# A change to a kernel

A Trainium2 kernel in raw Bass. Each change is traced through the code before it is run; then its result is given, and at the end why.

## The inputs

From the reference program:

~~~python
D_MODEL = 1024
BATCH = 1
SEQ = 256
DEPTH = 2
CHUNK = 64
Q_BLOCK = 128
N_A_LAYERS = DEPTH // 2
MLA_HEADS = 8
QK_NOPE = 128
QK_ROPE = 64
V_HEAD = 128
Q_LORA = 384
KV_LORA = 256
ROPE_BASE = 10000.0
SB_HEADS = 8
SB_HEAD = 128
D_FF = 2816
N_EXPERTS = 8
TOP_K = 2
D_FF_EXPERT = 2816
EPS = 1e-6
kernel_name = "yoco_mla_stickbreaking_moe_trunk"
_drawn_inputs = setup_inputs
def setup_inputs(seed: int = 0) -> dict:
    key = jax.random.key(seed)
    keys = iter(jax.random.split(key, 64))
    f32 = jnp.float32
    def w(shape, fan_in):
        return jax.random.normal(next(keys), shape, f32) * (fan_in ** -0.5)
    def g(n):
        return 1.0 + 0.01 * jax.random.normal(next(keys), (n,), f32)
    d = {}
    d["x"] = jax.random.normal(next(keys), (BATCH, SEQ, D_MODEL), f32)
    offsets = jax.random.randint(next(keys), (BATCH, 1), 0, 4096, dtype=jnp.int32)
    d["positions"] = offsets + jnp.arange(SEQ, dtype=jnp.int32)[None, :]
    def add_mla(i):
        d[f"attn_norm_{i}"] = g(D_MODEL)
        d[f"mla_w_down_{i}"] = w((D_MODEL, Q_LORA + KV_LORA + QK_ROPE), D_MODEL)
        d[f"mla_q_norm_{i}"] = g(Q_LORA)
        d[f"mla_w_uq_{i}"] = w((Q_LORA, MLA_HEADS * (QK_NOPE + QK_ROPE)), Q_LORA)
        d[f"mla_kv_norm_{i}"] = g(KV_LORA)
        d[f"mla_w_ukv_{i}"] = w((KV_LORA, MLA_HEADS * (QK_NOPE + V_HEAD)), KV_LORA)
        d[f"mla_w_o_{i}"] = w((MLA_HEADS * V_HEAD, D_MODEL), MLA_HEADS * V_HEAD)
    def add_sb(i):
        d[f"attn_norm_{i}"] = g(D_MODEL)
        d[f"sb_w_q_{i}"] = w((D_MODEL, SB_HEADS * SB_HEAD), D_MODEL)
        d[f"sb_w_o_{i}"] = w((SB_HEADS * SB_HEAD, D_MODEL), SB_HEADS * SB_HEAD)
    def add_dense(i):
        d[f"ffn_norm_{i}"] = g(D_MODEL)
        d[f"ffn_w_gate_up_{i}"] = w((D_MODEL, 2 * D_FF), D_MODEL)
        d[f"ffn_w_down_{i}"] = w((D_FF, D_MODEL), D_FF)
    def add_moe(i):
        d[f"ffn_norm_{i}"] = g(D_MODEL)
        d[f"moe_router_{i}"] = w((D_MODEL, N_EXPERTS), D_MODEL)
        d[f"moe_w_gate_up_{i}"] = w((N_EXPERTS, D_MODEL, 2 * D_FF_EXPERT), D_MODEL)
        d[f"moe_w_down_{i}"] = w((N_EXPERTS, D_FF_EXPERT, D_MODEL), D_FF_EXPERT)
    add_mla(0); add_dense(0)
    add_mla(1); add_moe(1)
    d["kv_shared_norm"] = g(D_MODEL)
    d["kv_shared_w"] = w((D_MODEL, 2 * SB_HEADS * SB_HEAD), D_MODEL)
    add_sb(2); add_dense(2)
    add_sb(3); add_moe(3)
    d["final_norm"] = g(D_MODEL)
    return d
def setup_inputs(seed=0):
    import zlib
    import numpy as np
    out = dict(_drawn_inputs(seed))
    spreads = {}
    factors = {'attn_norm_0': 3.372,
     'mla_q_norm_0': 8.0,
     'mla_kv_norm_0': 8.0,
     'ffn_norm_0': 3.881,
     'attn_norm_1': 8.0,
     'ffn_norm_1': 4.006,
     'kv_shared_norm': 7.728,
     'final_norm': 5.741}
    for name, (base, spread) in spreads.items():
        noise = np.random.default_rng([zlib.crc32(name.encode()), seed]).standard_normal(out[name].shape)
        drawn = base * np.exp(spread * noise) if base else spread * noise
        out[name] = __import__('jax').numpy.asarray(drawn.astype(out[name].dtype))
    for name, factor in factors.items():
        out[name] = (out[name] * factor).astype(out[name].dtype)
    return out
~~~

## The kernel

This version passes the check below. Parts that the changes do not touch are left out, as marked.

~~~python
import numpy as np
from contextlib import ExitStack
import concourse.bass as bass
from concourse import mybir
F32 = mybir.dt.float32
F32R = mybir.dt.float32r
I32 = mybir.dt.int32
ALU = mybir.AluOpType
ACT = mybir.ActivationFunctionType
AX = mybir.AxisListType.X
P = 128
SEQ, D = 256, 1024
TC = SEQ // P
KD = D // P
# ... lines 15 to 20 left out
N_EXP = 8
# ... lines 22 to 30 left out
NG = FF // GW
# ... lines 32 to 36 left out
GA = 6
# ... lines 38 to 46 left out
PAIRS = N_EXP - NS
OVF = 6
FIRST_OVF = 2 * PAIRS
ITEMS = FIRST_OVF + OVF
# ... lines 51 to 72 left out
def pieces(x, j):
    at, w = 2048 + 512 * (j - 4), sub_width(j)
    return [(place + at - c, k, a) for place, k, a, c, n in segments(x) if c <= at and at + w <= c + n]
# ... lines 76 to 79 left out
    if j == SUB - 1:
        return [t[:, b * P:(b + 1) * P] for b in range(w // P)]
    v = t.rearrange("p (u q n) -> p u n q", n=2, q=P)
    return [v[:, b // 2, b % 2, :] for b in range(w // P)]
def small_place(f):
    if f < 16:
        return f // 8 * 8 + 2 * (f % 4) + f % 8 // 4
    return 16 + 2 * (f % 2) + (f - 16) // 2 if f < 20 else f
G_ATTN0, G_Q, G_KV, G_FFN0, G_KVSH, G_ATTN1, G_FFN1, G_ALL = 0, 8, 11, 13, 21, 29, 37, 45
def half_width(h):
    return DOWN if h < H_UQ else 4 * QH if h < H_UKV else HALF
def gain_of(h):
    for first, last, g, chunks in ((H_UQ, H_UKV, G_Q, 3), (H_UKV, H_WO, G_KV, 2),
                                   (H_SBK, H_SBQ, G_KVSH, KD), (H_SBQ, H_SBV, G_ATTN1, KD), (H_SBV, H_SBO, G_KVSH, KD)):
        if first <= h < last:
            return g + (h - first) % chunks
    return None
def build(nc, t, out):
    with ExitStack() as ctx:
        def sb(name, shape, dt=F32):
            return ctx.enter_context(nc.sbuf_tensor(name, shape, dt))
        def sem(name):
            return ctx.enter_context(nc.semaphore(name))
        raw = sb("raw", [P, RAW, 2 * HALF])
        whi = sb("whi", [P, RING, HALF], F32R)
        wlo = sb("wlo", [P, RING, HALF], F32R)
        h = sb("h", [P, TC, D])
        xhi = sb("xhi", [P, KD, SEQ], F32R)
        xlo = sb("xlo", [P, KD, SEQ], F32R)
        ident = sb("ident", [P, P])
        ones = sb("ones", [P, P])
        before = sb("before", [P, P])
        iota = sb("iota", [P, P])
        gcol = sb("gcol", [P, G_ALL])
        ss = sb("ss", [P, 5, TC])
        ms = sb("ms", [P, 5, TC])
        rstd = sb("rstd", [P, 5, TC])
        minus_half = sb("minus_half", [P, 4])
        rb = sb("rb", [P, SEQ])
        ident_r = sb("ident_r", [P, P], F32R)
        hide_r = sb("hide_r", [P, P], F32R)
        one = sb("one", [P, 1])
        table_scratch = sb("table_scratch", [P, 1])
        router = sb("router", [P, KD, N_EXP])
        pm_tab = sb("pm_tab", [P, ITEMS, 2, TC])
        g_tab = sb("g_tab", [P, ITEMS, TC])
        item_expert = sb("item_expert", [P, ITEMS], I32)
        final_i = sb("final_i", [P, 1], I32)
        pm = sb("pm", [P, 2, TC])
        gt = sb("gt", [P, TC])
        def over(*specs):
            with ExitStack() as e:
                return [e.enter_context(nc.sbuf_tensor(n, s, d)) for n, s, d in specs]
        kT, qT, v, qrT, krT, chi, clo = over(
            ("kT", [P, HEADS, SEQ], F32), ("qT", [P, HEADS, SEQ], F32), ("v", [P, TC, D], F32),
            ("qrT", [P, 4, SEQ], F32), ("krT", [P, 2, SEQ], F32),
            ("chi", [P, CC, SEQ], F32R), ("clo", [P, CC, SEQ], F32R))
        squares_out_0, cn, _, rot, rt, kr, _, prob, probT, hide, grow = over(
            ("squares_out_0", [P, TC, D], F32), ("cn", [P, TC, Q_LORA + KV_LORA], F32), ("gap0", [P, 768], F32),
            ("rot", [P, TC, HEADS, ROPE], F32), ("rt", [P, 2, HEADS, ROPE // 2], F32),
            ("kr", [P, TC, 2 * ROPE], F32),
            ("gap1", [P, 6 * SEQ + 256], F32), ("prob", [P, 2, 384], F32), ("probT", [P, 2, 384], F32),
            ("hide", [P, P], F32), ("grow", [P, P], F32))
        diag, = over(("diag", [P, TC, P], F32))
        _, ang, ang_k, cos, sin, invf, posi, posf, mx, nmx, rs, rr, css, cfac, qscale, half_mask, half_mask_r = over(
            ("gap2", [P, 6 * 1024 + 1536 + 2560], F32), ("ang", [P, TC, 32], F32), ("ang_k", [P, TC, 32], F32),
            ("cos", [P, TC, 32], F32), ("sin", [P, TC, 32], F32), ("invf", [P, 32], F32),
            ("posi", [P, TC], I32), ("posf", [P, TC], F32),
            ("mx", [P, HEADS, 2], F32), ("nmx", [P, HEADS, 2], F32), ("rs", [P, HEADS, 2], F32),
            ("rr", [P, HEADS, 2], F32), ("css", [P, 2, TC], F32), ("cfac", [P, 2, TC], F32),
            ("qscale", [P, 2, TC], F32), ("half_mask", [P, P], F32), ("half_mask_r", [P, P], F32R))
        hhi, hlo, xm, gu, sel, selT, xs, selN = over(
            ("hhi", [P, 2 * GA, SEQ], F32R), ("hlo", [P, 2 * GA, SEQ], F32R),
            ("xm", [P, TC, D], F32), ("gu", [P, 2, TC, GW], F32), ("sel", [P, TC, P], F32),
            ("selT", [P, SEQ], F32R), ("xs", [P, KD, SMALL], F32), ("selN", [P, SEQ], F32R))
        hT, ys = over(("hT", [P, FC * SMALL], F32), ("ys", [P, 512], F32))
        gbc = gu[:, :, :, :].rearrange("p a c g -> p (a c g)")
        gm = gu[:, :, :, :].rearrange("p a c g -> p a (c g)")
        ehi = hhi[:, :, :].rearrange("p c t -> p (c t)").rearrange("p (c t) -> p c t", t=P)
        elo = hlo[:, :, :].rearrange("p c t -> p (c t)").rearrange("p (c t) -> p c t", t=P)
        skT, sqT, sv, sp, neg_ones, neg_from = over(
            ("skT", [P, HEADS, SEQ], F32), ("sqT", [P, HEADS, SEQ], F32), ("sv", [P, TC, D], F32),
# ... lines 162 to 168 stand in the diff
                ("rt_oh", [P, ITEMS, N_EXP], F32), ("rt_prod", [P, ITEMS, N_EXP], F32),
                ("rt_m1", [P, TC], F32), ("rt_m2", [P, TC], F32),
                ("rt_den", [P, TC], F32), ("rt_best", [P, TC], F32), ("rt_rank", [P, N_EXP], F32),
                ("rt_cnt", [P, N_EXP], F32), ("rt_tf", [P, ITEMS], F32),
                ("rt_better", [P, TC], F32), ("rt_first_msk", [P, TC], F32), ("rt_first_pos", [P, TC], F32))[1:]
        xr, router_w, lgT, collect = over(
            ("xr", [P, KD, SEQ], F32), ("rt_router_w", [P, KD, 32], F32), ("rt_lgT", [P, SEQ], F32), ("rt_collect", [P, N_EXP], F32))
        yout, yg = over(("yout", [P, TC, D], F32), ("yg", [P, TC, D], F32))
        ps = ctx.enter_context(nc.psum_tensor("ps", [P, 8, 512], F32))
        landed = [sem(f"landed{i}") for i in range(RAW)]
        hi_made = sem("hi_made")
        lo_made = sem("lo_made")
        used = sem("used")
        gain0_in = sem("gain0_in")
        small_in = sem("small_in")
        pos_in = sem("pos_in")
        x_in = [sem(f"x_in{n}") for n in range(2)]
        h_ready = [None] + [sem(f"h_ready{n}") for n in range(1, 5)]
        consts = sem("consts")
        pool_step = sem("pool_step")
        dve_step = sem("dve_step")
        act_step = sem("act_step")
        ss_ready = [sem(f"ss_ready{n}") for n in range(5)]
        rstd_ready = [sem(f"rstd_ready{n}") for n in range(5)]
        rb_diag, rb_mm, rb_ready = sem("rb_diag"), sem("rb_mm"), sem("rb_ready")
        xm_ready = sem("xm_ready")
        TRS = 4
        x_tr = [sem(f"x_tr{n}") for n in range(TRS)]
        xhi_ready = [sem(f"xhi_ready{n}") for n in range(TRS)]
        xlo_ready = [sem(f"xlo_ready{n}") for n in range(TRS - 1)]
        g_tr, g_ready = sem("g_tr"), sem("g_ready")
        rc_ready, sin_ready, ident_ready = sem("rc_ready"), sem("sin_ready"), sem("ident_ready")
        c_ss, cfac_ready, cq_ready, ckv_ready, kr_scaled, kr_ready, kr_tr, krT_ready = (
            sem(n) for n in ("c_ss", "cfac_ready", "cq_ready", "ckv_ready", "kr_scaled", "kr_ready", "kr_tr", "krT_ready"))
        c_tr, chi_ready, clo_ready = sem("c_tr"), sem("chi_ready"), sem("clo_ready")
        qn_done, qT_ready, kn_done, kT_ready = sem("qn_done"), sem("qT_ready"), sem("kn_done"), sem("kT_ready")
        krT_zero, suffix_ready = sem("krT_zero"), sem("suffix_ready")
        rot_done = sem("rot_done")
        rot_ready, v_ready, rot_tr, qrT_ready = sem("rot_ready"), [sem(f"v_ready{c}") for c in range(TC)], sem("rot_tr"), sem("qrT_ready")
        s_done, max_done, exp_done, pn_ready = sem("s_done"), sem("max_done"), sem("exp_done"), sem("pn_ready")
        pt_done, probT_ready, o_done, o_hi, o_lo = (sem(n) for n in ("pt_done", "probT_ready", "o_done", "o_hi", "o_lo"))
        skT_ready, sv_ready, sqT_ready = sem("skT_ready"), [sem(f"sv_ready{c}") for c in range(TC)], sem("sqT_ready")
        z_done, ln_done, sp_ready, c_done, a_ready = (
            sem(n) for n in ("z_done", "ln_done", "sp_ready", "c_done", "a_ready"))
        so_done, so_hi, so_lo, sv_half = sem("so_done"), sem("so_hi"), sem("so_lo"), sem("sv_half")
        silu_done = [sem(f"silu_done{n}") for n in range(3)]
        gated = [sem(f"gated{n}") for n in range(3)]
        gu_tr = [sem(f"gu_tr{n}") for n in range(3)]
        h_hi = [sem(f"h_hi{n}") for n in range(3)]
        h_lo = [sem(f"h_lo{n}") for n in range(3)]
        lg_done, gap_ready, gap_exp = (sem(n) for n in ("lg_done", "gap_ready", "gap_exp"))
        msk_ready, pos_done, items_ready = sem("msk_ready"), sem("pos_done"), sem("items_ready")
        router_ready, so_half, counted, tables_ready, wo_half = (
            sem(n) for n in ("router_ready", "so_half", "counted", "tables_ready", "wo_half"))
        pm_ready, sel_ready, gathered, xe_hi, xe_lo = (sem(n) for n in ("pm_ready", "sel_ready", "gathered", "xe_hi", "xe_lo"))
        sel_tr, selT_ready, y_hi, y_lo, scattered, gt_ready = (sem(n) for n in ("sel_tr", "selT_ready", "y_hi", "y_lo", "scattered", "gt_ready"))
        gbc_in, yg_ready, stored = sem("gbc_in"), sem("yg_ready"), sem("stored")
        y_ready = [sem(f"y_ready{c}") for c in range(TC)]
        small_used, small_silu, small_gated, small_tr, hT_ready, xs_ready, ys_ready = (
            sem(n) for n in ("small_used", "small_silu", "small_gated", "small_tr", "hT_ready", "xs_ready", "ys_ready"))
        even_done, selN_ready = sem("even_done"), sem("selN_ready")
        block = ctx.enter_context(nc.Block())
        def raw_half(hh):
            return raw[:, (hh // 2) % RAW, (hh % 2) * HALF:(hh % 2) * HALF + half_width(hh)]
        def w_hi(hh):
            return whi[:, hh % RING, :]
        def w_lo(hh):
            return wlo[:, hh % RING, :]
        def bank_gu(x, c, par):
            return 2 * par + c
        def bank_tr(x, par):
            return 4 + par
        def bank_out(x, c, n):
            return 6 + n if c == 0 else n
        def parity(x, j):
            return (j + 1) % 2 if x == 1 else j % 2
        X_BANKS = [(0, 1, 2, 3), (2, 3, 4, 5), (0, 2, 1, 3), (6, 7, 0, 1)]
        LG_BANKS = (5, 3)
        LAST_TR = 5
        FFN = [(GA, 2, H_FFN), (NG - GA, 2, H_FFN_B)]
        def moe_landed(x, g):
            slot = (U_MOE + x) % RAW
            of_slot = [n for n in range(FU) if (U_MOE + n) % RAW == slot]
            a_unit = 32 * sum(u % RAW == slot for u in range(U_MOE))
            within = 16 * sum(transfers(n) for n in of_slot if n <= x)
            return landed[slot], g * (16 * sum(transfers(n) for n in of_slot)) + a_unit + within
        def unit_raw(x):
            return raw[:, (U_MOE + x) % RAW, :]
        def unit_split(t, x):
            r = (H_MOE + 2 * x) % RING
            return t[:, r:r + 2, :].rearrange("p a w -> p (a w)")
        @block.sync
        def _(sp_eng):
# ... lines 262 to 280 left out
            def item_unit(x, w_gu, w_dn):
                u = U_MOE + x
                if x < GU:
                    for place, k, a, c, n in segments(x):
                        sp_eng.dma_start(raw[:, u % RAW, place:place + n], w_gu[k * P:(k + 1) * P, a * FF + c:a * FF + c + n]
# ... lines 286 to 337 left out
            order = list(range(2 * GA)) + [2 * NG + n for n in range(GA)] + \
                list(range(2 * GA, 2 * NG)) + [2 * NG + n for n in range(GA, NG)]
            for n, x_unit in enumerate(order):
# ... lines 341 to 348 left out
            def at(t):
                return expert(sp_eng.value_load(item_expert[0:1, bass.ds(t, 1)], min_val=0, max_val=N_EXP - 1))
# ... lines 351 to 366 left out
        def _(pool):
# ... lines 368 to 413 left out
            for r, value in enumerate(ORDER[0:FIRST_OVF]):
                last = nc.gpsimd.memset(order[:, r:r + 1], float(value))
# ... lines 416 to 424 left out
            def rows8(a):
                return a.unsqueeze(1).to_broadcast([P, N_EXP, N_EXP])
            def of_rows(a, n):
                return a.unsqueeze(1).to_broadcast([P, n, N_EXP])
            pool.wait_ge(counted, 2)
            step(G.tensor_scalar(key[:, :], cnt[:, :], float(N_EXP), None, ALU.mult))
            step(G.tensor_tensor(key[:, :], key[:, :], iota[:, 0:N_EXP], ALU.add))
            step(G.memset(key[:, 0:1], -1.0))
            compare(less[:, :, :], rows8(key[:, :]), key[:, :].unsqueeze(2).to_broadcast([P, N_EXP, N_EXP]), ALU.is_lt)
            step(sum8(place[:, :].unsqueeze(2), lambda a, b: less[:, :, a:b]))
            step(G.tensor_scalar(cap2[:, :], place[:, :], 0.5, None, ALU.is_gt))
            step(G.tensor_scalar(wide[:, :], place[:, :], NS + 0.5, None, ALU.is_gt))
            step(G.tensor_tensor(wide[:, :], wide[:, :], cap2[:, :], ALU.subtract))
            step(G.tensor_scalar(wide[:, :], wide[:, :], 1.0, None, ALU.add))
            step(G.tensor_scalar(cap[:, :], wide[:, :], -float(P - SMALL), -float(SMALL), ALU.mult, ALU.add))
            step(G.tensor_tensor(ovf[:, :], cnt[:, :], cap[:, :], ALU.add))
            step(G.tensor_scalar(ovf[:, :], ovf[:, :], 0.0, None, ALU.is_gt))
            step(G.tensor_tensor(wide[:, :], wide[:, :], ovf[:, :], ALU.mult))
            step(G.tensor_tensor(cap2[:, :], ovf[:, :], wide[:, :], ALU.subtract))
# ... lines 444 to 450 left out
            running(csum, wide, key)
            running(csum2, cap2, key)
            n_wide, n_narrow = csum[:, N_EXP - 1:N_EXP], csum2[:, N_EXP - 1:N_EXP]
            step(G.tensor_scalar(extra[:, 0:1], n_wide, 1.0, None, ALU.min))
            step(G.tensor_scalar(extra[:, 1:2], n_narrow, 0.5, None, ALU.is_gt))
            step(G.tensor_scalar(extra[:, 2:3], n_narrow, 2.5, None, ALU.is_gt))
            step(G.tensor_tensor(extra[:, 1:2], extra[:, 1:2], extra[:, 2:3], ALU.add))
            step(G.tensor_scalar(extra[:, 1:2], extra[:, 1:2], n_wide, None, ALU.max))
            step(G.tensor_scalar(cap2[:, :], csum2[:, :], extra[:, 0:1], None, ALU.mult))
            step(G.tensor_tensor(cap2[:, :], cap2[:, :], csum2[:, :], ALU.add))
            step(G.tensor_tensor(extra[:, 2:3], n_narrow, extra[:, 0:1], ALU.mult))
            step(G.tensor_scalar(extra[:, 2:3], extra[:, 2:3], extra[:, 1:2], None, ALU.max))
            step(G.tensor_scalar(csum[:, :], csum[:, :], 2.0, -1.0, ALU.mult, ALU.add))
            step(G.tensor_tensor(csum[:, :], csum[:, :], cap2[:, :], ALU.subtract))
            step(G.tensor_tensor(csum[:, :], csum[:, :], wide[:, :], ALU.mult))
            step(G.tensor_tensor(csum[:, :], csum[:, :], cap2[:, :], ALU.add))
            compare(oh[:, 0:FIRST_OVF, :], of_rows(place[:, :], FIRST_OVF),
                    order[:, 0:FIRST_OVF].unsqueeze(2).to_broadcast([P, FIRST_OVF, N_EXP]), ALU.is_equal)
            compare(oh[:, FIRST_OVF:, :], of_rows(csum[:, :], OVF),
                    iota[:, 1:1 + OVF].unsqueeze(2).to_broadcast([P, OVF, N_EXP]), ALU.is_equal)
            step(G.tensor_tensor(oh[:, FIRST_OVF:, :], oh[:, FIRST_OVF:, :], of_rows(ovf[:, :], OVF), ALU.mult))
            step(G.tensor_tensor(prod[:, :, :], oh[:, :, :], of_rows(iota[:, 0:N_EXP], ITEMS), ALU.mult))
            step(sum8(tf[:, :].unsqueeze(2), lambda a, b: prod[:, :, a:b]))
            G.tensor_copy(item_expert[:, :], tf[:, :]).then_inc(items_ready, 1)
            G.tensor_scalar(final_i[:, :], extra[:, 2:3], float(PAIRS - 1), None, ALU.add).then_inc(items_ready, 1)
            step(G.tensor_tensor(posc[:, :, :], posn[:, :, :], cap[:, :].unsqueeze(1).to_broadcast([P, TC, N_EXP]), ALU.add))
            for c in range(TC):
                step(G.tensor_tensor(prod[:, 0:FIRST_OVF, :], oh[:, 0:FIRST_OVF, :], of_rows(posn[:, c, :], FIRST_OVF), ALU.mult))
                step(G.tensor_tensor(prod[:, FIRST_OVF:, :], oh[:, FIRST_OVF:, :], of_rows(posc[:, c, :], OVF), ALU.mult))
                step(sum8(pm_tab[:, :, 0, c].unsqueeze(2), lambda a, b: prod[:, :, a:b]))
                step(G.tensor_tensor(prod[:, :, :], oh[:, :, :], of_rows(msk[:, c, :], ITEMS), ALU.mult))
                step(sum8(pm_tab[:, :, 1, c].unsqueeze(2), lambda a, b: prod[:, :, a:b]))
            pool.wait_ge(counted, 3)
            step(G.tensor_tensor(m2[:, :], den[:, :], m1[:, :], ALU.mult))
            step(G.tensor_tensor(oh1[:, :, :], oh1[:, :, :], m1[:, :].unsqueeze(2).to_broadcast([P, TC, N_EXP]), ALU.mult))
            step(G.tensor_tensor(oh2[:, :, :], oh2[:, :, :], m2[:, :].unsqueeze(2).to_broadcast([P, TC, N_EXP]), ALU.mult))
            step(G.tensor_tensor(gates[:, :, :], oh1[:, :, :], oh2[:, :, :], ALU.add))
            for c in range(TC):
                step(G.tensor_tensor(prod[:, :, :], oh[:, :, :], of_rows(gates[:, c, :], ITEMS), ALU.mult))
                last = sum8(g_tab[:, :, c].unsqueeze(2), lambda a, b: prod[:, :, a:b])
# ... lines 491 to 505 left out
        def _(act):
# ... lines 507 to 553 left out
            copy(gcol[:, 0:KD], ps[:, 7, 0:KD]).then_inc(g_ready, 1)
# ... lines 555 to 561 left out
            copy(gcol[:, KD:], ps[:, 0, KD:G_ALL]).then_inc(g_ready, 1)
# ... lines 563 to 811 left out
            for b in range(4):
                act.wait_ge(x_tr[3], b + 1)
                copy(xr[:, b % 2 * 4:b % 2 * 4 + 4, b // 2 * P:b // 2 * P + P],
                     ps[:, X_BANKS[3][b], :].rearrange("p (k s) -> p k s", k=4)).then_inc(xhi_ready[3], 1)
            for c in range(TC):
                act.wait_ge(lg_done, c + 1)
                copy(lgT[:, c * P:(c + 1) * P], ps[:, LG_BANKS[c], 0:P]).then_inc(xhi_ready[3], 1)
# ... lines 819 to 823 left out
            nc.scalar.activation(den[:, :], best[:, :], ACT.Exp).then_inc(gap_exp, 1)
# ... lines 825 to 845 left out
        def _(dve):
# ... lines 847 to 1040 left out
            split_low(31)
            def residual(ready, bank):
                for n in range(2):
                    for c in range(TC):
                        hv = h[:, c, n * 512:(n + 1) * 512]
                        V.tensor_tensor(hv, ps[:, bank(c, n), :], hv, ALU.add).then_inc(ready, 1)
            def ffn(x):
                n, nt, base = FFN[x]
                def gate(j):
                    for c in range(nt):
                        dve.wait_ge(silu_done[x], j * nt + c + 1)
                        g = gu[:, j % 2, c, :]
                        up = ps[:, bank_gu(x, c, parity(x, j)), GW:2 * GW]
                        V.scalar_tensor_tensor(out=g, in0=up, scalar=rstd[:, 1, c:c + 1], in1=g,
                                               op0=ALU.mult, op1=ALU.mult).then_inc(gated[x], 1)
                def low(j):
                    dve.wait_ge(h_hi[x], j + 1)
                    src = ps[:, bank_tr(x, j % 2), 0:2 * nt * P]
                    hi = hhi[:, 2 * j:2 * j + 2, :]
                    lo = hlo[:, 2 * j:2 * j + 2, :]
                    V.tensor_tensor(lo.rearrange("p a s -> p (a s)"), src, hi.bitcast(F32).rearrange("p a s -> p (a s)"),
                                    ALU.subtract).then_inc(h_lo[x], 1)
                for j in range(n):
                    if j >= 1:
                        gate(j - 1)
                    if j >= 2:
                        low(j - 2)
                    for m in range(0, 4, 2):
                        split_low_unit(base + RING + 4 * j + m)
                gate(n - 1)
                low(n - 2)
                for f in range(2 * n):
                    if x != 1 or f < 2 * n - 1:
                        split_low(base + RING + 4 * n + f)
                    if f == LAST_TR:
                        low(n - 1)
            def gathered_low(i):
                for b in range(2):
                    dve.wait_ge(xe_hi, i * KD + 4 * b + 4)
                    for k in range(4 * b, 4 * b + 4):
                        V.scalar_tensor_tensor(out=xlo[:, k, 0:P], in0=ps[:, 6 + b, (k % 4) * P:(k % 4 + 1) * P],
                                               scalar=gcol[:, G_FFN1 + k:G_FFN1 + k + 1], in1=xhi[:, k, 0:P].bitcast(F32),
                                               op0=ALU.mult, op1=ALU.subtract).then_inc(xe_lo, 1)
            def item_gates(g):
                dve.wait_ge(h_ready[4], g * 4 + 4)
                V.tensor_copy(gt[:, :], g_tab[:, bass.ds(g, 1), :].rearrange("p a c -> p (a c)")).then_inc(gt_ready, 1)
            def choose(g, following):
                V.tensor_copy(pm[:, :, :], pm_tab[:, bass.ds(g, 1), :, :].rearrange("p a b c -> p (a b) c")).then_inc(pm_ready, 1)
                dve.wait_ge(pm_ready, g)
                dve.wait_ge(sel_tr, g)
                for c in range(TC):
                    if following == "small":
                        o = sel[:, c, :].rearrange("p (a s) -> p a s", a=2)
                        slots = iota[:, 0:SMALL].unsqueeze(1).to_broadcast([P, 2, SMALL])
                    else:
                        o, slots = sel[:, c, :], iota[:, :]
                    V.tensor_scalar(o, slots, pm[:, 0, c:c + 1], pm[:, 1, c:c + 1],
                                    ALU.is_equal, ALU.mult).then_inc(sel_ready, 1)
            def add_in(g):
                dve.wait_ge(gt_ready, g + 1)
                for c in range(TC):
                    for n in range(2):
                        dve.wait_ge(scattered, g * 4 + 2 * c + n + 1)
                        hv = h[:, c, n * 512:(n + 1) * 512]
                        V.scalar_tensor_tensor(out=hv, in0=ps[:, 4 + 2 * c + n, :], scalar=gt[:, c:c + 1], in1=hv,
                                               op0=ALU.mult, op1=ALU.add).then_inc(h_ready[4], 1)
            def big(i, g, following):
                def gate(j):
                    dve.wait_ge(silu_done[2], i * SUB + j + 1)
                    w = sub_width(j)
                    up = ps[:, up_bank(j), :] if j < SUB - 1 else ps[:, up_bank(j), w:2 * w]
                    V.tensor_tensor(gm[:, j % 2, 0:w], up, gm[:, j % 2, 0:w], ALU.mult).then_inc(gated[2], 1)
                def low(j):
                    dve.wait_ge(h_hi[2], i * SUB + j + 1)
                    w = sub_width(j)
                    chunks = slice(4 * j, 4 * j + w // P)
                    V.tensor_tensor(elo[:, chunks, :].rearrange("p a s -> p (a s)"), ps[:, TR_BANK, 0:w],
                                    ehi[:, chunks, :].bitcast(F32).rearrange("p a s -> p (a s)"), ALU.subtract).then_inc(h_lo[2], 1)
                for x in range(2, FU):
                    if x in (7, 15, 21):
# ... lines 1121 to 1127 stand in the diff
                    if x == FU - 1:
                        for m in range(2):
                            dve.wait_ge(y_hi, i * 2 + m + 1)
                            V.tensor_tensor(xlo[:, 4 * m:4 * m + 4, P:SEQ], ps[:, 4 + m, :].rearrange("p (a s) -> p a s", a=4),
                                            xhi[:, 4 * m:4 * m + 4, P:SEQ].bitcast(F32), ALU.subtract).then_inc(y_lo, 1)
                    if x + 3 < FU or following == "big":
                        split_low_unit(H_MOE + RING + 2 * x, i)
                    if x in (7, 15, 21):
                        gate({7: 1, 15: 3, 21: 5}[x])
                    if x == 29 and following == "big":
                        gathered_low(i + 1)
                if following == "big":
                    for x in range(3, 5):
                        split_low_unit(H_MOE + 2 * x, i + 1)
                add_in(g)
            def small(p, g, following):
                def gate(j):
                    dve.wait_ge(small_silu, p * SMALL_GROUPS + j + 1)
                    w = SMALL_WIDTH[j]
                    up = ps[:, 2 * j + 1, :] if j < 2 else ps[:, j - 2, w:2 * w]
                    V.tensor_tensor(gm[:, j % 2, 0:w], up, gm[:, j % 2, 0:w], ALU.mult).then_inc(small_gated, 1)
                gate(0)
                item_gates(g)
                if following is not None:
                    choose(g + 1, following)
                for j in range(1, SMALL_GROUPS):
                    gate(j)
                if following == "big":
                    gathered_low(p + 1)
                dve.wait_ge(small_used, p * FU + FU)
                V.tensor_copy(ys[:, :], ps[:, 4, :]).then_inc(ys_ready, 1)
                if following == "big":
                    for x in range(3):
                        split_low_unit(H_MOE + 2 * x, p + 1)
                add_in(g)
                if following == "big":
                    for x in range(3, 5):
                        split_low_unit(H_MOE + 2 * x, p + 1)
            squares(1, 1, xm[:, 1, :])
            dve.wait_ge(rstd_ready[1], 1)
            for x in range(2):
                ffn(x)
                dve.wait_ge(used, FFN[x][2] + 6 * FFN[x][0])
                residual(h_ready[2], lambda c, n: bank_out(x, c, n))
            def evacuate(dst, bank0, ready, scale):
                for b in range(4):
                    V.scalar_tensor_tensor(out=dst[:, 2 * b:2 * b + 2, :], in0=ps[:, bank0 + b, :].rearrange("p (a s) -> p a s", a=2),
                                           scalar=scale, in1=rb[:, :].unsqueeze(1).to_broadcast([P, 2, SEQ]),
                                           op0=ALU.mult, op1=ALU.mult).then_inc(ready, 1)
            def softplus(g):
                dve.wait_ge(ln_done, g + 1)
                V.scalar_tensor_tensor(out=sp[:, 4 * g:4 * g + 4, :], in0=ps[:, 4 * g:4 * g + 4, 0:384], scalar=0.0,
                                       in1=sp[:, 4 * g:4 * g + 4, :], op0=ALU.max, op1=ALU.add).then_inc(sp_ready, 1)
            def heads_low(g):
                for hd in range(4 * g, 4 * g + 4):
                    dve.wait_ge(so_hi, hd + 1)
                    V.tensor_tensor(xlo[:, hd, :], ps[:, hd, 0:SEQ], xhi[:, hd, :].bitcast(F32), ALU.subtract).then_inc(so_lo, 1)
            x_low(2)
            split_low(H_SBK + RING - 1)
            squares(2, 1, sp[:, :, :].rearrange("p a s -> p (a s)")[:, D:2 * D])
            for m in range(8):
                if m == 1:
                    dve.wait_ge(rstd_ready[2], 1)
                    row_factors(1, lambda c: rstd[:, 2, c:c + 1])
                split_low(H_SBK + RING + m)
            dve.wait_ge(rb_ready, 2)
            dve.wait_ge(used, H_SBQ)
            evacuate(skT, 4, skT_ready, 1.0)
            for m in range(8):
                split_low(H_SBQ + RING + m)
            dve.wait_ge(used, H_SBV)
            evacuate(sqT, 0, sqT_ready, SB_SCALE)
            for m in range(4):
                split_low(H_SBV + RING + m)
            softplus(0)
            for m in range(4, 6):
                split_low(H_SBV + RING + m)
            dve.wait_ge(used, H_SBO)
            V.tensor_scalar(sv[:, 1, 0:512], ps[:, 6, :], rstd[:, 2, 1:2], None, ALU.mult).then_inc(sv_ready[1], 1)
            for m in range(6, 8):
# ... lines 1208 to 1213 left out
            step(V.tensor_scalar(rank[:, :], iota[:, 0:N_EXP], -1.0, float(N_EXP), ALU.mult, ALU.add))
            step(V.memset(router_w[:, :, :], 0.0))
            V.tensor_tensor(router_w[:, :, 0:N_EXP], router[:, :, :],
                            gcol[:, G_FFN1:G_FFN1 + KD].unsqueeze(2).to_broadcast([P, KD, N_EXP]), ALU.mult)
            V.tensor_reduce(collect[:, :], ident[:, :].rearrange("p (j m) -> p m j", m=32)[:, 0:N_EXP, :], AX, ALU.add).then_inc(router_ready, 1)
# ... lines 1219 to 1233 left out
            step(V.tensor_copy(lg[:, :, :].rearrange("p c e -> p (c e)"), ps[:, 2, 0:TC * N_EXP]))
            step(V.tensor_tensor(sc8[:, :, :], lg[:, :, :], lg[:, :, 0:1].to_broadcast([P, TC, N_EXP]), ALU.is_gt))
            step(V.tensor_reduce(better[:, :], sc8[:, :, :], AX, ALU.add))
            V.tensor_scalar(first_msk[:, :], better[:, :], 1.5, None, ALU.is_lt).then_inc(msk_ready, 1)
            def per_token(a):
                return a.unsqueeze(2).to_broadcast([P, TC, N_EXP])
            rank_b = rank[:, :].unsqueeze(1).to_broadcast([P, TC, N_EXP])
            def pick(logits, largest, chosen):
                step(V.tensor_reduce(largest, logits, AX, ALU.max))
                step(V.tensor_tensor(sc8[:, :, :], logits, per_token(largest), ALU.is_equal))
                step(V.tensor_tensor(sc8[:, :, :], sc8[:, :, :], rank_b, ALU.mult))
                step(V.tensor_reduce(best[:, :], sc8[:, :, :], AX, ALU.max))
                step(V.tensor_tensor(chosen, sc8[:, :, :], per_token(best[:, :]), ALU.is_equal))
            pick(lg[:, :, :], m1[:, :], oh1[:, :, :])
            dve.wait_ge(pos_done, 1)
            step(V.tensor_copy(first_pos[:, :], ps[:, 5, 280:280 + TC]))
            for c in range(TC):
                V.tensor_scalar(sel[:, c, :], iota[:, :], first_pos[:, c:c + 1], first_msk[:, c:c + 1],
                                ALU.is_equal, ALU.mult).then_inc(sel_ready, 1)
            step(V.scalar_tensor_tensor(out=lg2[:, :, :], in0=oh1[:, :, :], scalar=NEG, in1=lg[:, :, :],
                                        op0=ALU.mult, op1=ALU.add))
            pick(lg2[:, :, :], m2[:, :], oh2[:, :, :])
            V.tensor_tensor(msk[:, :, :], oh1[:, :, :], oh2[:, :, :], ALU.add).then_inc(msk_ready, 1)
            step(V.tensor_tensor(best[:, :], m2[:, :], m1[:, :], ALU.subtract))
            V.tensor_tensor(best[:, :], best[:, :], rstd[:, 3, :], ALU.mult).then_inc(gap_ready, 1)
# ... lines 1259 to 1262 left out
            V.tensor_copy(posn[:, :, :].rearrange("p c e -> p (c e)"), ps[:, 5, 288:304]).then_inc(counted, 1)
            V.tensor_copy(cnt[:, :], ps[:, 5, 304:312]).then_inc(counted, 1)
            dve.wait_ge(gap_exp, 1)
            step(V.tensor_scalar(m1[:, :], den[:, :], 1.0, None, ALU.add))
            V.reciprocal(m1[:, :], m1[:, :]).then_inc(counted, 1)
# ... lines 1268 to 1289 left out
        def _(pe):
# ... lines 1291 to 1308 left out
            def tokens_of(c, k, hh, banks):
                for n in range(2):
                    w = slice(n * 512, (n + 1) * 512)
                    last = mm3(ps[:, banks[c][n], :], xhi[:, k, c * P:(c + 1) * P], xlo[:, k, c * P:(c + 1) * P],
                               w_hi(hh)[:, w], w_lo(hh)[:, w], k == 0, k == KD - 1)
# ... lines 1314 to 1318 left out
            def features_out(k, hh, bank0):
                for hd in range(HEADS):
                    w = slice(hd * P, (hd + 1) * P)
                    last = mm3(ps[:, bank0 + hd // 2, (hd % 2) * SEQ:(hd % 2 + 1) * SEQ], w_hi(hh)[:, w], w_lo(hh)[:, w],
                               xhi[:, k, :], xlo[:, k, :], k == 0 and hd % 2 == 0, k == KD - 1)
# ... lines 1324 to 1327 left out
            pe.transpose(ps[:, 7, 0:KD], grow[0:KD, :], ident[0:KD, 0:KD]).then_inc(g_tr, 1)
# ... lines 1329 to 1331 left out
            for k in range(KD):
# ... lines 1333 to 1337 left out
                for c in range(TC):
                    for n, (a, b) in enumerate(((0, Q_LORA), (Q_LORA, DOWN))):
                        last = mm3(ps[:, 4 + 2 * c + n, 0:b - a], xhi[:, k, c * P:(c + 1) * P], xlo[:, k, c * P:(c + 1) * P],
                                   w_hi(H_DOWN + k)[:, a:b], w_lo(H_DOWN + k)[:, a:b], k == 0, k == KD - 1)
# ... lines 1342 to 1474 left out
            def products(x, j):
# ... lines 1476 to 1478 left out
                def unit(m, c):
                    hh = base + 4 * j + m
                    for kk in range(2):
                        k = 2 * m + kk
                        w = slice(kk * 512, (kk + 1) * 512)
                        last = mm3(ps[:, bank_gu(x, c, parity(x, j)), :],
                                   xhi[:, k, c * P:(c + 1) * P], xlo[:, k, c * P:(c + 1) * P],
                                   w_hi(hh)[:, w], w_lo(hh)[:, w], k == 0, k == KD - 1)
# ... lines 1487 to 1533 left out
            def gather(g, slots):
                pe.wait_ge(sel_ready, g * 2 + 2)
                for k in range(KD):
# ... lines 1537 to 1541 left out
            def big_unit(x, i, g):
# ... lines 1543 to 1545 left out
                if x < 16:
                    k = x % 8
                    if x < 8:
                        pe.wait_ge(xe_lo, i * KD + k + 1)
                    if x == 8:
                        pe.wait_ge(h_ready[4], g * 4 + 4)
                    for n in range(2):
                        j = 2 * (x // 8) + n
                        for a in range(2):
# ... lines 1555 to 1557 left out
                            last = mm3(ps[:, up_bank(j) if a else sub_bank(j), :], xhi[:, k, 0:P], xlo[:, k, 0:P],
                                       whi_x[:, w], wlo_x[:, w], k == 0, k == KD - 1)
                        if k == KD - 1 and n == 0:
                            last.then_inc(even_done, 1)
                else:
                    if x == 16:
                        pe.wait_ge(gated[2], i * SUB + 2)
                    for place, k, a in pieces(x, 4):
                        w = slice(place, place + 512)
                        last = mm3(ps[:, up_bank(4) if a else sub_bank(4), :], xhi[:, k, 0:P], xlo[:, k, 0:P],
                                   whi_x[:, w], wlo_x[:, w], k == 0, k == KD - 1)
                    if x == GU - 1:
                        last.then_inc(even_done, 1)
                    for place, k, a in pieces(x, 5):
                        w = slice(place, place + 256)
                        last = mm3(ps[:, sub_bank(5), a * 256:(a + 1) * 256], xhi[:, k, 0:P], xlo[:, k, 0:P],
                                   whi_x[:, w], wlo_x[:, w], k == 0 and a == 0, k == KD - 1)
                last.then_inc(used, 2)
            def small_unit(x, p, g):
                pe.wait_ge(*moe_landed(x, g))
                r = unit_raw(x)
                if x < 16:
                    k = x % 8
                    if x < 8:
                        pe.wait_ge(xs_ready, p * KD + k + 1)
                    for a in range(2):
                        for n in range(2):
                            w = slice(a * 1024 + n * 512, a * 1024 + (n + 1) * 512)
                            last = mm(ps[n * SMALL:(n + 1) * SMALL, 2 * (x // 8) + a, :], xs[:, k, :], r[:, w], k == 0, k == KD - 1)
                else:
                    if x == 16:
                        pe.wait_ge(small_gated, p * SMALL_GROUPS + 1)
                    for j in (4, 5):
                        half = sub_width(j) // 2
                        for place, k, a in pieces(x, j):
                            for n in range(2):
                                w = slice(place + n * half, place + (n + 1) * half)
                                last = mm(ps[n * SMALL:(n + 1) * SMALL, j - 4, a * half:(a + 1) * half], xs[:, k, :], r[:, w],
                                          k == 0 and a == 0, k == KD - 1)
                last.then_inc(small_used, 1)
            def selection(following, i):
                if following == "big":
                    pe.wait_ge(xe_lo, i * KD + KD)
                else:
                    pe.wait_ge(xs_ready, i * KD + KD)
# ... lines 1603 to 1721 left out
            for k in range(KD):
# ... lines 1723 to 1731 left out
            for k in range(KD):
# ... lines 1733 to 1741 left out
            for c in range(TC):
                for k in range(5, KD):
# ... lines 1744 to 1782 left out
            for c in range(TC):
                for k in range(KD):
# ... lines 1785 to 1787 left out
                    last = mm(ps[32 * j:32 * (j + 1), LG_BANKS[c], 0:P], router_w[:, k, :], xr[:, k, c * P:(c + 1) * P], k < 4, k >= 4)
                last.then_inc(lg_done, 1)
                keep_clock(2, 4)
            for c in range(TC):
                pe.wait_ge(xhi_ready[3], 4 + c + 1)
                last = mm(ps[:, 2, c * N_EXP:(c + 1) * N_EXP], lgT[:, c * P:(c + 1) * P], collect[:, :], c == 0, True)
# ... lines 1794 to 1796 left out
            mm(ps[:, 5, 280:282], before[:, :], first_msk[:, :], True, False)
            mm(ps[:, 5, 281:282], ones[:, :], first_msk[:, 0:1], False, True).then_inc(pos_done, 1)
# ... lines 1799 to 1802 left out
            mm(ps[:, 5, 288:304], before[:, :], msk[:, :, :].rearrange("p c e -> p (c e)"), False, False)
            mm(ps[:, 5, 296:304], ones[:, :], msk[:, 0, :], False, True)
            mm(ps[:, 5, 304:312], ones[:, :], msk[:, 0, :], False, False)
            mm(ps[:, 5, 304:312], ones[:, :], msk[:, 1, :], False, True).then_inc(pos_done, 1)
# ... lines 1807 to 1835 left out
~~~

## The check

Each version is built for the chip and then run in the instruction-level simulator with its race detector on. The run must end, and the outputs must be finite and agree with the reference within bounds. A version can fail by a data race, a semaphore race, a deadlock, NaN or inf, wrong values, a read of memory that it has not written, or a refusal by the build. The simulator fills memory that was never written with NaN and refuses most reads of bytes that still belong to an earlier tile.

## Change 1, to the kernel above

~~~diff
--- before.py
+++ after.py
@@ -162,7 +162,7 @@
             ("sp", [P, HEADS, 384], F32), ("neg_ones", [P, P], F32), ("neg_from", [P, P], F32))
         lg, lg2, oh1, oh2, sc8, msk, gates, posn, posc, ovf, csum, key, place, cap, cap2, wide, csum2, extra, less, order, oh, prod, \
             m1, m2, den, best, rank, cnt, tf, better, first_msk, first_pos = over(
-                ("before_rt", [P, 5120], F32), *[(f"rt_{n}", [P, TC, N_EXP], F32) for n in
+                ("before_rt", [P, 5632], F32), *[(f"rt_{n}", [P, TC, N_EXP], F32) for n in
                   ("lg", "lg2", "oh1", "oh2", "sc8", "msk", "gates", "posn", "posc")],
                 *[(f"rt_{n}", [P, N_EXP], F32) for n in ("ovf", "csum", "key", "place", "cap", "cap2", "wide", "csum2", "extra")],
                 ("rt_less", [P, N_EXP, N_EXP], F32), ("rt_order", [P, ITEMS], F32),
@@ -1121,7 +1121,7 @@
                         gate({7: 0, 15: 2, 21: 4}[x])
                     if x in HIDDEN_AT:
                         low(HIDDEN_AT.index(x))
-                    if x == 14:
+                    if x == 25:
                         dve.wait_ge(tables_ready, 1)
                         item_gates(g)
                         choose(g + 1, following)
~~~

### Trace

1. Hunk 1 grows the filler `before_rt` from `[P, 5120]` to `[P, 5632]` floats, so every `rt_*` buffer (`lg` … `first_pos`) moves up 512 floats, or 2048 bytes. Hunk 2 moves `dve.wait_ge(tables_ready, 1)`, `item_gates(g)` and `choose(g + 1, following)` in `big` from x = 14 to x = 25. It writes `gt`, `pm`, `sel`, and touches semaphores `tables_ready`, `h_ready[4]`, `gt_ready`, `pm_ready`, `sel_tr`, `sel_ready`.

2. Base of the overlays. `over` closes its ExitStack on return, so each call starts at the same address; call it 0. In the MoE group, `hhi` is 12*256*4 = 12288 bytes, `hlo` is 12288..24576, and `xm` is 24576..32768. In the stick-breaking group, `skT` is 0..8192, `sqT` 8192..16384, `sv` 16384..24576, and `sp` starts at 24576.

3. Start of the tables. Before, 5120*4 = 20480, the start of `sv[:, 1, :]`. After, 5632*4 = 22528, the start of `sv[:, 1, 512:]`. The `elo` chunk c lies at 12288 + 512c, so chunks 16..19 (j = 4) are 20480..22528 and chunks 20, 21 (j = 5) are 22528..23552. The move clears `low(4)` of the tables; that fits the later tables wait.

4. Length of the tables. NS is left out. A place of 0 or above NS is wide (capacity 128) and places 1..NS are narrow, with 2*PAIRS first items for 8 experts. If each expert has one first item, PAIRS = 4, FIRST_OVF = 8, ITEMS = 14; a smaller NS only makes ITEMS larger. Sum in bytes: nine [TC, N_EXP] give 576; nine [N_EXP] give 288, total 864; `less` 256, 1120; `order` 56, 1176; `oh` 448, 1624; `prod` 448, 2072; `m1`, `m2`, `den`, `best` 32, 2104; `rank`, `cnt` 64, 2168; `tf` 56, 2224; `better`, `first_msk`, `first_pos` 24, 2248. Any padding lengthens this.

5. End of the tables. Before, 20480 + 2248 = 22728, below `xm`. After, 22528 + 2248 = 24776, which is 200 bytes above 24576. Without padding, `prod` ends at 24600, so its last 24 bytes and all of `m1`, `m2`, `den`, `best`, `rank`, `cnt`, `tf`, `better`, `first_msk`, `first_pos` lie in `xm[:, 0, 0:50]`. Does `xm` live at the same time?

6. Lifetime of `xm`. `h` is changed by `add_in` after every item, while each item's gather must take the unchanged normalised tokens, and `xm` with `xm_ready` has the shape of that copy. The writer and the lines inside `gather` are left out, so this role is inferred. Item 0 is released by `sel_ready` >= 2, incremented right after `first_pos` is copied. After that, DVE still writes `best`, `m2`, `cnt`, then `m1` by `V.tensor_scalar(m1...)` and `V.reciprocal`; ACT writes `den`; Pool writes `tf`, `m2` and `prod` until `tables_ready`. Pool's table work runs beneath item 0: the DVE wait for it stood at x = 14 and now stands at x = 25.

7. Is there an order between those writes and PE's read of `xm[:, 0, 0:P]` in the gather, or the writer of `xm`? `pe.wait_ge(sel_ready, g * 2 + 2)` with g = 0 passes before `counted` 3 and before `items_ready`. No printed wait makes gather 0 follow the Pool tables, and later gathers read the damaged columns as well. The suspicion stays open into a fault: `m1`, `den`, `tf` and `prod` share bytes with `xm` with no order in the printed lines, and the data would be wrong either way.

8. The earlier neighbour: `order` moves from about 21600, in the first-half columns of `sv[:, 1]`, to about 23648, in `sv[:, 1, 512:]`, values of heads 4 to 7. Pool memsets it early. The gate on that memset is in left-out lines; if it does not follow PE's reads of the second half, this is another race. `rank` also moves, from `sv` into `sp`; its gate is left out too.

9. Hunk 2, g = 0: `item_gates` waits `h_ready[4]` >= 4, already due by x = 8 on PE. `choose(1)` waits `pm_ready` 0 and `sel_tr` 0, which are met. For `low(5)`, HIDDEN_AT is left out, so whether it follows x = 25 is not shown. `big` still calls `choose` once per item, so counts hold; no cycle appears in printed lines.

10. Weighing: the 2 KiB shift fits a deliberate dodge of `elo` chunks 16..19, but the tables are longer than 2048 bytes and run into `xm`, with a possible second race on `sv`. The detector should meet unordered accesses first; wrong values would only follow. The forecast is a data race.

Verdict before the run: it fails with a data race (chance of passing: 7 in 100).

### Result

The version failed with a data race.

~~~text
RaceCondition: Single-core race (core 0)
WRITE(rt_better) without proper synchronization with prior op WRITE(xm) which is Activation instruction #261, but this WRITE is only synchronized with Activation instructions through #260.
Prior Instruction I-4037 : ACT Activation wait:S[rstd_ready3]>=1 out=[dt.float32@xm_set:[[2048, 128], [1, 1024]]] in=[dt.float32@h_set:[[2048, 128], [1, 1024]], 0, dt.float32@rstd_set+6:[[10, 128], [1, 1]], 0] func=ActivationFunctionType.Copy  update:S[xm_ready]++1
Current Instruction I-5698 : DVE TensorReduce wait:S[dve_step]>=61 out=[dt.float32@rt_better_set:[[2, 128], [1, 2]]] in=[dt.float32@rt_sc8_set:[[16, 128], [8, 2], [1, 8]]] op=AluOpType.add axis=AxisListType.X  update:S[dve_step]++1
~~~

## Trying a fix

Steps 5 to 7 found it: `rt_better` lies in `xm[:, 0]`, and DVE I-5698 is ordered only through Activation #260, while I-4037, #261, writes `xm`. The repair needs bytes idle until `tables_ready`: `xs`, and the dead scratch past `selN`; `order` leaves `sv` too.

~~~diff
--- before.py
+++ after.py
@@ -161,11 +161,12 @@
             ("skT", [P, HEADS, SEQ], F32), ("sqT", [P, HEADS, SEQ], F32), ("sv", [P, TC, D], F32),
             ("sp", [P, HEADS, 384], F32), ("neg_ones", [P, P], F32), ("neg_from", [P, P], F32))
-        lg, lg2, oh1, oh2, sc8, msk, gates, posn, posc, ovf, csum, key, place, cap, cap2, wide, csum2, extra, less, order, oh, prod, \
+        lg, lg2, oh1, oh2, sc8, msk, gates, posn, posc, ovf, csum, key, place, cap, cap2, wide, csum2, extra, less, oh, prod, _, order, \
             m1, m2, den, best, rank, cnt, tf, better, first_msk, first_pos = over(
-                ("before_rt", [P, 5632], F32), *[(f"rt_{n}", [P, TC, N_EXP], F32) for n in
+                ("before_rt", [P, 9728], F32), *[(f"rt_{n}", [P, TC, N_EXP], F32) for n in
                   ("lg", "lg2", "oh1", "oh2", "sc8", "msk", "gates", "posn", "posc")],
                 *[(f"rt_{n}", [P, N_EXP], F32) for n in ("ovf", "csum", "key", "place", "cap", "cap2", "wide", "csum2", "extra")],
-                ("rt_less", [P, N_EXP, N_EXP], F32), ("rt_order", [P, ITEMS], F32),
+                ("rt_less", [P, N_EXP, N_EXP], F32),
                 ("rt_oh", [P, ITEMS, N_EXP], F32), ("rt_prod", [P, ITEMS, N_EXP], F32),
+                ("rt_gap", [P, 264], F32), ("rt_order", [P, ITEMS], F32),
                 ("rt_m1", [P, TC], F32), ("rt_m2", [P, TC], F32),
                 ("rt_den", [P, TC], F32), ("rt_best", [P, TC], F32), ("rt_rank", [P, N_EXP], F32),
~~~

With ITEMS likely 14, the large tables fill 38912 to 40928, inside `xs`, first written after `choose(1)`. The gap reaches 41984, and the small ones end by 42400 even if padded to 32 bytes, below `half_mask`. No `elo`, `xm`, `sv` or `selN` byte is shared and the space total stays. The risk is the wait at x = 25: a PE gather placed earlier, in lines left out, would deadlock. A pass is more likely than not. Chance of passing: 68 in 100.

The patched version passed the check.

The run confirms that the tables fit clear of `xm` and that the wait at x = 25 ends; the patched version was not run on a chip. The patch cures the overlap without added order, but gives up the start at 5632 floats. That `xs` is first written after `choose(1)`, that the scratch past `selN` is dead, and that GW is 256 and ITEMS 14, which the offsets assume, rest on left-out lines. Neither hunk was tested alone.

## Why change 1 failed

Two buffers that are live at the same time must not share bytes. Buffers used one after the other may share them if waits or explicit drains order every access to the shared bytes through the one before every access to them through the other. The rule is from the code and the message. The Trainium skill's overview says engines run in parallel and synchronise only through semaphores. Before the change, the same table lines were safe from this clash because the list ended below `xm`. A chip can be harmed: whichever of the table values and the normalised tokens lands later overwrites the other. That the gather reads `xm` is likely, its lines being left out.

The trace in hindsight. The forecast was right. Step 5 decided it; the recount agrees.

Step 9 is false: "`choose(1)` waits `pm_ready` 0 and `sel_tr` 0". Inside `choose` the argument is 1, so both waits are for 1; `pm_ready` comes from DVE's own copy, `sel_tr` presumably from PE in left-out lines.

Step 7 also asked about the writer of `xm`, but named only table buffers written after the release of gather 0; the reported pair is earlier, `better` against ACT's write of `xm`. Step 6 inferred the role of `xm`; the message confirms the writer. ITEMS = 14 was an assumption that fits.

Step 8 doubted `order` in `sv[:, 1, 512:]` and `rank` in `sp`; the patched version moved both out.

To carry over. When a filler that places a hand-made overlay grows, work out the new byte range of every buffer behind it and compare it with the ranges in the other overlays. In SBUF, no range may meet a buffer that is live then, or one whose accesses to those bytes by compute instructions neither a wait nor an explicit drain orders against the new writes.
